# Bidirectional gated delta rule and gated linear attention layer, with projections

A Trainium2 kernel in Tile, and a series of changes to it. Each change is traced through the code, then its result is given.

The kernel normalises and transposes `x` into high and low halves `hh` and `hl`, and projects it on TensorE with weights that are split the same way. For each of eight heads, `gdn_project` makes q, k and v, `gdn_inverse` inverts the triangular block matrices into `um`, and `gdn_scan` walks eight 128-token blocks in both directions, carrying a state `S[d]` and summing outputs in two PSUM banks. A gated linear attention branch, gates and the output projection follow. Tiles live in pools whose tags have fixed slot counts, and Tile derives the semaphores and slot waits from the accesses. `keep_in_program_order` fixes the order of table loads and chosen activations on ScalarE.

## The inputs

The reference program's inputs, by name, type and shape:

~~~text
x: float32 [1, 1024, 1024]
ln_pre_w: float32 [1, 1024]
w_in: float32 [1, 1024, 9280]
conv_w: float32 [1, 5, 3072]
a_log_fwd: float32 [1, 8]
a_log_bwd: float32 [1, 8]
dt_bias_fwd: float32 [1, 8]
dt_bias_bwd: float32 [1, 8]
gdn_norm_w: float32 [1, 128]
w_proj_gdn: float32 [1, 1024, 1024]
gk_w2_fwd: float32 [1, 16, 512]
gk_b2_fwd: float32 [1, 512]
gk_w2_bwd: float32 [1, 16, 512]
gk_b2_bwd: float32 [1, 512]
gla_norm_w: float32 [1, 256]
w_proj_gla: float32 [1, 1024, 1024]
w_out: float32 [1, 1024, 1024]
ln_post_w: float32 [1, 1024]
~~~

## The kernel

This version passes the check below. Parts that the changes do not touch are left out, as marked.

~~~python
from contextlib import ExitStack, contextmanager
import concourse.bass as bass
import concourse.tile as tile
from concourse import mybir
from concourse._compat import with_exitstack
from concourse.act_sets import SETS
F32 = mybir.dt.float32
F32R = mybir.dt.float32r
AF = mybir.ActivationFunctionType
ALU = mybir.AluOpType
P = 128
T = 1024
D = 1024
NT = T // P
KD = D // P
KH = KD // 2
HA = 8
HB = 4
EPS = 1e-6
C_Z = 3072
C_AB = 4096
C_QB = 4128
C_KB = 4640
C_VB = 5152
C_GB = 6176
C_R = 7200
C_GA = 7232
C_GBT = 8256
WRAW, WSPLIT, XS, XP = 2, 4, 4, 2
A_BUFS = (2, 3, 3)
A_ORDER = (1, 0, 2)
X_POOL = (1, 3, 5, 7)
LO_POOL = "azqv"
GA_AHEAD, GA_HEAD = 2, 2
GDN_FILL = [0, 0, 0, 0, 0, 0, 0, 13]
GLA_FILL = [1, 1, 1]
EXP_LN = [t.name for t in SETS].index("natural_log_exp_and_others")
SILU = [t.name for t in SETS].index("silu_and_others")
SQRT = [t.name for t in SETS].index("sqrt_and_others")
P_HEAD = 100000
P_Z = 115000
P_Y = 10000
P_DT = 12000
P_FILL = 10000000
CONSTS = {}
def const_array():
# ... lines 47 to 53 left out
    parts["il"] = f(k >= i)
    parts["su"] = f(k > i)
    parts["sl"] = f(k < i)
    cf = np.where(i >= 64, f((k >= 64) & (k <= i)), -f((k > i) & (k <= 63)))
# ... lines 58 to 67 left out
    for n, a in parts.items():
        CONSTS[n] = (off, a.shape[1])
        off += a.shape[1]
    return np.ascontiguousarray(np.concatenate(list(parts.values()), 1), dtype=np.float32)
@with_exitstack
def layer_kernel(
# ... lines 74 to 78 left out
):
# ... lines 80 to 83 left out
    PS = bass.MemoryType.PSUM
    const = ctx.enter_context(tc.tile_pool(name="const", bufs=1))
    small = ctx.enter_context(tc.tile_pool(name="small", bufs=2))
    wpool = ctx.enter_context(tc.tile_pool(name="wpool", bufs=2))
    gpool = ctx.enter_context(tc.tile_pool(name="gpool", bufs=2))
    hpool = ctx.enter_context(tc.tile_pool(name="hpool", bufs=1))
    dram = ctx.enter_context(tc.tile_pool(name="dram", bufs=1, space=bass.MemoryType.DRAM))
    pj = ctx.enter_context(tc.tile_pool(name="pj", bufs=2, space=PS))
    pg = ctx.enter_context(tc.tile_pool(name="pg", bufs=2, space=PS))
    psc = ctx.enter_context(tc.tile_pool(name="psc", bufs=1, space=PS))
    pacc = ctx.enter_context(tc.tile_pool(name="pacc", bufs=1, space=PS))
    @contextmanager
    def at(priority):
        before = tc.cur_priority
        tc.cur_priority = priority
        yield
        tc.cur_priority = before
    def bank(pool, tag, name):
        return pool.tile([P, 512], F32, tag=tag, name=name)
    def pool_mul(o, a, b):
        nc.vector.tensor_tensor(o, a, b, op=ALU.mult)
    def pool_add(o, a, b):
        nc.vector.tensor_tensor(o, a, b, op=ALU.add)
    def half(t):
        return slice(t * 512, t * 512 + 512)
    def by128(t):
        return t.rearrange("p (n i) -> p n i", i=P)
    def mm3(ps, lh, ll, rh, rl, n):
        steps = [(a, b, k) for k in range(n) for a, b in ((lh, rh), (lh, rl), (ll, rh))]
        for s, (a, b, k) in enumerate(steps):
            nc.tensor.matmul(ps, lhsT=a(k), rhs=b(k), start=(s == 0), stop=(s == len(steps) - 1))
    gdn_w = const.tile([P, 1], F32, name="gdn_w")
    gla_w = const.tile([P, 2], F32, name="gla_w")
    eps_t = {}
    for n, e in (("e6", EPS), ("eq", EPS * EPS * P), ("one", 1.0)):
        eps_t[n] = const.tile([P, 1], F32, name=f"eps_{n}")
        nc.gpsimd.memset(eps_t[n], e)
    hh = [hpool.tile([P, KD, 512], F32R, name=f"hh{i}") for i in range(2)]
    hl = [hpool.tile([P, KD, 512], F32R, name=f"hl{i}") for i in range(2)]
    oa_d, ob_d = (dram.tile([P, KD, T], F32, name=f"o{n}_d") for n in "ab")
    eg_d = dram.tile([2, HA, T], F32, name="eg_d")
    cr_d = dram.tile([HA, 2, T], F32, name="cr_d")
    z_d = dram.tile([P, HA, T], F32, name="z_d")
    r_d = dram.tile([32, T], F32, name="r_d")
    r3_d = dram.tile([2, 3, 17, T], F32, name="r3_d")
    w3_d = dram.tile([2, 3, 17, HB, 2, P], F32, name="w3_d")
    gt_d = [dram.tile([P, KD, T], F32, name=f"gt_d{i}") for i in range(2)]
    def split(src, hi, lo):
        nc.scalar.copy(hi, src)
        nc.vector.tensor_tensor(lo, src, hi.bitcast(F32), op=ALU.subtract)
    def load_w(src, cols, name, g):
        n = sum(w for _, w, _ in cols)
        kn = 512 // n
        raw = wpool.tile([P, kn, n], F32, tag="wraw", name=f"raw_{name}_{g}", bufs=WRAW)
# ... lines 138 to 140 left out
        hi = wpool.tile([P, kn, n], F32R, tag="whi", name=f"hi_{name}_{g}", bufs=WSPLIT)
        lo = wpool.tile([P, kn, n], F32R, tag="wlo", name=f"lo_{name}_{g}", bufs=WSPLIT)
# ... lines 143 to 154 left out
    def plan_gates(place, n):
        gate_at[place] = [left.pop(0) for _ in range(min(n, len(left)))]
        plan.extend(gate_of(i) for i in gate_at[place])
# ... lines 158 to 176 left out
    def load_ahead():
        while len(loaded) < min(used[0] + WSPLIT, len(halves)):
            n_, src_, cols_, g_ = halves[len(loaded)]
            loaded.append(load_w(src_, cols_, n_, g_))
    def next_w(name, g):
        u = used[0]
        assert halves[u][0] == name and halves[u][3] == g, (halves[u], name)
        load_ahead()
        used[0] += 1
        return loaded[u]
    def project_tokens(name, th, evac):
# ... lines 188 to 199 left out
        for b in range(2):
            evac(b, ps[b])
    def piece(ps, hi, lo, src, th, g, kn, cols=slice(0, 512)):
        for k in range(kn):
            kk = g * kn + k
            for a, b in ((hi, src[0]), (hi, src[1]), (lo, src[0])):
                nc.tensor.matmul(ps[:, cols], lhsT=a[:, k, :], rhs=b[th][:, kk, cols],
                                 start=kk == 0 and a is hi and b is src[0],
                                 stop=kk == KD - 1 and a is lo)
    def project(name, evac, src=None):
        ps = [bank(pj, "pj", f"pj_{name}_{th}") for th in range(2)]
        for g in range(2):
            hi, lo = next_w(name, g)
            for th in range(2):
                piece(ps[th], hi, lo, src or (hh, hl), th, g, KH)
        for th in range(2):
            evac(th, ps[th])
    def in_steps(name, ps, gn):
        w = [next_w(name, g) for g in range(gn)]
        def step(th, cols):
            for g in range(gn):
                piece(ps[th], *w[g], (hh, hl), th, g, KD // gn, cols)
        return [lambda th=th, c=c: step(th, slice(c, c + 256)) for th in range(2) for c in (0, 256)]
    def project_out(name, dst):
        def evac(th, ps):
            for c in range(2):
                g_ = gpool.tile([P, 256], F32, tag="gt", name=f"g{name}_{th}_{c}")
                nc.scalar.copy(g_, ps[:, 256 * c:256 * c + 256])
                nc.sync.dma_start(dst[:, half(th)][:, 256 * c:256 * c + 256], g_)
        project(name, evac)
    def gates(place):
        for i in gate_at[place]:
            project_out(f"t{i}", gt_d[i // KD][:, i % KD])
    mconst_cm = tc.tile_pool(name="mconst", bufs=1)
# ... lines 234 to 236 left out
    call = mconst.tile([P, CONSTS["su"][0]], F32, name="call")
    cw = mconst.tile([P, 24, 5], F32, name="cw")
    def cst(n):
        o, w = CONSTS[n]
        return call[:, o:o + w]
# ... lines 242 to 245 left out
    def table(n):
        tc.keep_in_program_order(nc.scalar.add_instruction(mybir.InstLoadActFuncSet(
            name=nc.get_next_instruction_name(), engine=mybir.EngineType.Activation, ins=[], outs=[],
            act_func_set_id=n)))
    def exp_ln_table():
        table(EXP_LN)
    table(SQRT)
    with tc.tile_pool(name="xpool", bufs=2) as xpool:
        xt = [xpool.tile([P, D], F32, tag="xt", name=f"xt{t}", bufs=NT) for t in range(NT)]
        wpre = xpool.tile([P, D], F32, tag="wpre", name="wpre", bufs=1)
        cwn = xpool.tile([5, 3 * D], F32, name="cwn", tag="cwn", bufs=1)
# ... lines 257 to 262 left out
        def stats(t):
            sq = xpool.tile([P, D], F32, tag="xq", name=f"sq{t}")
            ss, r = (xpool.tile([P, 1], F32, tag=n, name=f"{n}{t}", bufs=NT) for n in ("ssx", "rx"))
            i = nc.scalar.activation(sq, xt[t], AF.Square, accum_out=ss)
            if t < 4:
                tc.keep_in_program_order(i)
            tc.keep_in_program_order(nc.scalar.activation(r, ss, AF.Sqrt, bias=eps_t["e6"][:, 0:1], scale=1.0 / D))
            nc.vector.reciprocal(r, r)
            r_x[t] = r
        pts = {}
        def scaled(t):
            xs = xpool.tile([P, D], F32, tag="xs", name=f"xs{t}", bufs=XS)
            if t in X_POOL:
                nc.gpsimd.tensor_tensor(xs, xt[t], wpre, op=ALU.mult)
                nc.vector.tensor_scalar(xs, xs, r_x[t], None, op0=ALU.mult)
            else:
                nc.vector.scalar_tensor_tensor(xs, xt[t], r_x[t], wpre, op0=ALU.mult, op1=ALU.mult)
            pts[t] = [bank(*((psc, f"s{g}") if t % 2 else (pg, "g")), f"pt{t}_{g}") for g in range(2)]
            for g in range(2):
                for j in range(4):
                    k = 4 * g + j
                    nc.tensor.transpose(pts[t][g][:, j * P:(j + 1) * P], xs[:, k * P:(k + 1) * P], ident)
        def halves_of(t):
            for g in range(2):
                sl = (slice(None), slice(4 * g, 4 * g + 4), slice((t % 4) * P, (t % 4 + 1) * P))
                split(by128(pts[t][g]), hh[t // 4][sl], hl[t // 4][sl])
# ... lines 289 to 307 left out
        ps_sm = [pacc.tile([64, 512], F32, tag=f"o{th}", name=f"pj_sm_{th}") for th in range(2)]
# ... lines 309 to 319 left out
    SC = [P, 2, HA, NT]
    be = mconst.tile(SC, F32, name="be")
    nb = mconst.tile(SC, F32, name="nb")
    ev = mconst.tile([P, 2, 3, HA, NT], F32, name="ev")
    nE = mconst.tile(SC, F32, name="nE")
    def scan_gates(pool):
        ta_, tb_, tc_ = (pool.tile([P, 512], F32, tag="t2", name=f"scr{i}", bufs=4) for i in range(3))
        part = lambda t, o, n: t[:, o * P:(o + n) * P]
        v4 = lambda t: t.rearrange("p (d h n) -> p d h n", h=HA, n=NT)
        alog = tc_[:, 0:2 * HA].rearrange("p (d h) -> p d h", h=HA)
        dtb = tc_[:, 2 * HA:4 * HA].rearrange("p (d h) -> p d h", h=HA)
        for d, (al, dt) in enumerate(((a_log_fwd, dt_bias_fwd), (a_log_bwd, dt_bias_bwd))):
            nc.scalar.dma_start(alog[:, d, :], al.broadcast_to([P, HA]))
            nc.scalar.dma_start(dtb[:, d, :], dt.broadcast_to([P, HA]))
        smT = pool.tile([64, T], F32, tag="osq", name="smT", bufs=1)
        msk = pool.tile([P, 4, P], F32, tag="t2", name="msk", bufs=4)
        nc.scalar.dma_start(msk[:, 0:2], consts[:, CONSTS["su"][0]:CONSTS["su"][0] + 2 * P].rearrange("p (d i) -> p d i", d=2))
        nc.scalar.dma_start(msk[:, 2:4], consts[:, o_c:o_c + 260].rearrange("p (d i) -> p d i", d=2)[:, :, :P])
        strict, mid = ([msk[:, 2 * q + d] for d in range(2)] for q in range(2))
        ones = part(tb_, 3, 1)
        nc.gpsimd.memset(ones, 1.0)
        for th in range(2):
            nc.vector.tensor_copy(smT[:, half(th)], ps_sm[th])
        nc.sync.dma_start(r_d, smT[0:32])
        pab = bank(pg, "g", "pab")
# ... lines 345 to 350 left out
        av = v4(part(tb_, 0, 1))
        nc.vector.tensor_tensor(av, ab[:, 0:2], dtb.unsqueeze(3).broadcast_to(SC), op=ALU.add)
        sp = v4(part(tb_, 1, 1))
        lb = v4(part(tc_, 1, 1))
        for o, v in ((sp, av), (lb, ab[:, 2:4])):
            nc.scalar.activation(o, v, AF.Abs)
            nc.scalar.activation(o, o, AF.Exp, scale=-1.0)
            nc.scalar.activation(o, o, AF.Ln, bias=eps_t["one"][:, 0:1])
        nc.vector.scalar_tensor_tensor(fl(sp), fl(av), 0.0, fl(sp), op0=ALU.max, op1=ALU.add)
        nc.vector.scalar_tensor_tensor(fl(lb), fl(ab[:, 2:4]), 0.0, fl(lb), op0=ALU.min, op1=ALU.subtract)
        nc.scalar.activation(be, lb, AF.Exp)
        nc.scalar.activation(alog, alog, AF.Exp)
        lg = v4(part(tb_, 2, 1))
        nc.vector.tensor_tensor(lg, sp, alog.unsqueeze(3).broadcast_to(SC), op=ALU.mult)
        nc.vector.tensor_scalar(lg, lg, -1.0, None, op0=ALU.mult)
        psg = bank(pg, "g", "psg")
        for d in range(2):
            rhs = lg[:, d].rearrange("p h n -> p (h n)")
            for q, m in enumerate((mask[d], strict[d], ones)):
                o = (d * 3 + q) * 64
                nc.tensor.matmul(psg[:, o:o + 64], lhsT=m, rhs=rhs, start=True, stop=True)
            o = 384 + d * 64
            nc.tensor.matmul(psg[:, o:o + 64], lhsT=mid[d], rhs=rhs, start=True, stop=True)
        nc.scalar.activation(ev, psg[:, :384].rearrange("p (d q h n) -> p d q h n", d=2, q=3, h=HA), AF.Exp)
        nc.vector.tensor_scalar(nE, ev[:, :, 0], -1.0, None, op0=ALU.mult)
        cm = part(ta_, 0, 1)
        nc.vector.tensor_scalar(cm, psg[:, 384:512], 16.0, None, op0=ALU.mult)
        nc.vector.tensor_tensor(fl(nb), fl(lb), cm, op=ALU.subtract)
        peg = bank(pg, "g", "peg")
        for d in range(2):
            nc.tensor.transpose(peg[:64, d * P:(d + 1) * P], ev[:, d, 0].rearrange("p h n -> p (h n)"), ident)
            nc.tensor.transpose(peg[:64, (2 + d) * P:(3 + d) * P], cm[:, d * 64:d * 64 + 64], ident)
        eg = pool.tile([64, 4, P], F32, tag="t2", name="eg", bufs=4)
# ... lines 384 to 388 left out
    def finish(o_ps, wcol, rs, zs, o, dst, kc):
        pool_mul(zs, rs, zs)
        for sl, ps in o_ps:
            nc.vector.scalar_tensor_tensor(o[:, sl], ps, wcol, zs[:, sl], op0=ALU.mult, op1=ALU.mult)
        nc.sync.dma_start(dst[:, kc], o)
    def rs_of(sq, pair, lhsT, eps, name, banks):
        for i, b in enumerate(banks):
            pm = bank(*b, f"pm_{name}_{i}")
            if pair is None:
                nc.tensor.matmul(pm, lhsT=lhsT, rhs=sq[:, half(i)], start=True, stop=True)
            else:
                split(sq[:, half(i)], *pair)
                nc.tensor.matmul(pm, lhsT=lhsT, rhs=pair[0], start=True, stop=False)
                nc.tensor.matmul(pm, lhsT=lhsT, rhs=pair[1], start=False, stop=True)
            nc.scalar.activation(sq[:, half(i)], pm, AF.Ln, bias=eps_t[eps][:, 0:1])
        return nc.scalar.activation(sq, sq, AF.Exp, scale=-0.5)
    U = 2 * NT
    FW, BW = slice(0, NT), slice(NT, U)
    B32 = lambda b: slice(32 * b, 32 * b + 32)
    H64 = (slice(0, 64), slice(64, 128))
    def gdn_project(h, pool):
        a = [pool.tile([P, T], F32, tag=f"a{j}", name=f"{'qkv'[j]}{h}", bufs=A_BUFS[j]) for j in range(3)]
        silu = lambda t: tc.keep_in_program_order(nc.scalar.activation(t, t, AF.Silu))
        for j in A_ORDER:
            xp = pool.tile([P, T + 4], F32, tag="xp", name=f"xp{j}_{h}", bufs=XP)
            nc.gpsimd.memset(xp[:, 0:2], 0.0)
            nc.gpsimd.memset(xp[:, T + 2:T + 4], 0.0)
            evac = lambda th, ps: nc.scalar.copy(xp[:, 2 + th * 512:2 + th * 512 + 512], ps)
            if h == 0 and j == A_ORDER[0]:
                evac(0, ps_a[0])
                for i in range(2, 4):
                    a_steps[i]()
                evac(1, ps_a[1])
            else:
                project(f"a{j}_{h}", evac)
            ct = j * 8 + h
            if j == 0:
                nc.scalar.mul(a[j], xp[:, 0:T], cw[:, ct, 0:1])
            else:
                nc.vector.tensor_scalar(a[j], xp[:, 0:T], cw[:, ct, 0:1], None, op0=ALU.mult)
            for k in range(1, 5):
                nc.vector.scalar_tensor_tensor(a[j], xp[:, k:k + T], cw[:, ct, k:k + 1], a[j], op0=ALU.mult, op1=ALU.add)
            if h == 0 and j == A_ORDER[0]:
                table(SILU)
                silu(a[j])
                exp_ln_table()
        if h == 0:
            table(SILU)
            for j in A_ORDER[1:]:
                silu(a[j])
            exp_ln_table()
            with at(P_FILL):
                project_out("z0", z_d[:, 0])
            return a
        project_out(f"z{h}", z_d[:, h])
        zs[h - 1] = gdn_z(h - 1, pool)
        table(SILU)
        for t in a + [zs[h - 1]]:
            silu(t)
        exp_ln_table()
        return a
    zs = {}
    def gla_stacks(pool):
        t2 = lambda n, dt=F32: pool.tile([64, 512], dt, tag="t2", name=n, bufs=4)
        w2 = t2("w2")
        nc.gpsimd.memset(w2, 0.0)
        zero = t2("zero")
        nc.gpsimd.memset(zero, 0.0)
        for d, (w, b) in enumerate(((gk_w2_fwd, gk_b2_fwd), (gk_w2_bwd, gk_b2_bwd))):
            nc.sync.dma_start(w2[32 * d:32 * d + 16, :], w[0])
            nc.sync.dma_start(w2[32 * d + 16:32 * d + 17, :], b)
        wh, wl = t2("w2h", F32R), t2("w2l", F32R)
        split(w2, wh, wl)
        heads = lambda t: t.rearrange("r (h c) -> r h c", h=HB)
        for d in range(2):
            rows = slice(32 * d, 32 * d + 17)
            for i, w in enumerate((wh, wh, wl)):
                nc.sync.dma_start(w3_d[d, i, :, :, d], heads(w[rows].bitcast(F32)))
                nc.sync.dma_start(w3_d[d, i, :, :, 1 - d], heads(zero[0:17]))
        for th in range(2):
            r = t2(f"r{th}")
            nc.gpsimd.memset(r, 1.0)
            for d in range(2):
                nc.sync.dma_start(r[32 * d:32 * d + 16], r_d[16 * d:16 * d + 16, half(th)])
            rh, rl = t2(f"r{th}h", F32R), t2(f"r{th}l", F32R)
            split(r, rh, rl)
            for d in range(2):
                for i, a in enumerate((rh, rl, rh)):
                    nc.sync.dma_start(r3_d[d, i, :, half(th)], a[32 * d:32 * d + 17].bitcast(F32))
    def gdn_z(h, pool):
        z = pool.tile([P, T], F32, tag="zs", name=f"zs{h}", bufs=1)
        nc.sync.dma_start(z, z_d[:, h])
        return z
    def gdn_decay(h, pool):
        dt = pool.tile([P, U, P], F32, tag="dt", name=f"dt{h}", bufs=2)
        nc.sync.dma_start(dt.rearrange("p u i -> p (u i)"),
                          cr_d[h:h + 1].rearrange("h d t -> h (d t)").broadcast_to([P, 2 * T]))
        for d in range(2):
            s = 1 - 2 * d
            us = slice(d * NT, (d + 1) * NT)
            nc.gpsimd.affine_select(dt[:, us], dt[:, us], pattern=[[0, NT], [s, P]], compare_op=ALU.is_ge,
                                    fill=-1e30, base=0, channel_multiplier=-s)
            for n in range(NT):
                nc.scalar.activation(dt[:, d * NT + n], dt[:, d * NT + n], AF.Exp, bias=nb[:, d, h, n:n + 1])
        return dt
    def gdn_inverse(h, pool, sm, qkv, dt):
        qT, kT, vT = qkv
        t2 = lambda n, shape: pool.tile(shape, F32, tag="t2", name=f"{n}{h}", bufs=4)
        ktok = pool.tile([P, T], F32, tag="ktok", name=f"ktok{h}", bufs=2)
        vtok = vT
        n2 = sm.tile([P, NT], F32, tag="n2", name=f"n2_{h}")
        for g in range(2):
            pk = bank(pg, "g", f"pk{h}_{g}")
            for j in range(4):
                n = 4 * g + j
                nc.tensor.transpose(pk[:, j * P:(j + 1) * P], kT[:, n * P:(n + 1) * P], ident)
            nc.scalar.copy(ktok[:, half(g)], pk)
            for j in range(4):
                n = 4 * g + j
                sq = pk[:, j * P:(j + 1) * P]
                nc.scalar.activation(sq, sq, AF.Square, accum_out=n2[:, n:n + 1])
        rk2 = sm.tile([P, NT], F32, tag="rk2", name=f"rk2_{h}")
        nk = sm.tile([P, NT], F32, tag="nk", name=f"nk_{h}")
        nc.vector.tensor_scalar(n2, n2, EPS, None, op0=ALU.add)
        nc.vector.reciprocal(rk2, n2)
        c1 = sm.tile([P, 2, NT], F32, tag="c1", name=f"c1_{h}")
        c2 = sm.tile([P, 2, NT], F32, tag="c2", name=f"c2_{h}")
        nc.vector.tensor_tensor(c1, be[:, :, h], rk2.unsqueeze(1).broadcast_to([P, 2, NT]), op=ALU.mult)
        nc.vector.tensor_tensor(c2, c1, ev[:, :, 1, h], op=ALU.mult)
        um = pool.tile([P, U, P], F32, tag="um", name=f"um{h}", bufs=2)
        for g in range(2):
            pk = bank(pg, "g", f"pgr{h}_{g}")
            for j in range(4):
                ns = slice((4 * g + j) * P, (4 * g + j + 1) * P)
                nc.tensor.matmul(pk[:, j * P:(j + 1) * P], lhsT=kT[:, ns], rhs=kT[:, ns], start=True, stop=True)
            for j in range(4):
                n = 4 * g + j
                for d in range(2):
                    u = d * NT + n
                    nc.vector.scalar_tensor_tensor(um[:, u], pk[:, j * P:(j + 1) * P], rk2[:, n:n + 1], dt[:, u],
                                                   op0=ALU.mult, op1=ALU.mult)
        ul = t2("ul", [P, 32, U])
        uc = t2("uc", [P, NT, 32])
        for b in range(4):
            nc.scalar.copy(ul[B32(b), :, FW], um[B32(b), FW, B32(b)].rearrange("p u i -> p i u"))
            nc.vector.transpose(uc[B32(b)], um[B32(b), BW, B32(b)])
        nc.vector.tensor_copy(ul[:, :, BW], uc.rearrange("p u i -> p i u"))
        ul2 = pool.tile([P, 32, 32], F32, tag="ul2", name=f"ulb{h}", bufs=1)
        nc.vector.transpose(ul2, ul.unsqueeze(2).broadcast_to([P, 32, 2, U]))
        yl = t2("yl", [P, 32, 16])
        nc.gpsimd.dma_start(yl.rearrange("p r s -> p (r s)"), consts[:, o_y:o_y + 512])
        for i in range(31, 0, -1):
            for par in range(2):
# ... lines 542 to 545 left out
                tmp = sm.tile([P, 31 * 8], F32, tag=f"tmp{par}", name=f"tmp{h}_{i}_{par}", bufs=1)
                tv = tmp[:, :i * w_].rearrange("p (r s) -> p r s", s=w_)
                yv = yl.rearrange("p r (s e) -> p e r s", e=2)[:, par, :, s0:]
                nc.vector.tensor_tensor(tv, ul2[:, i, 0:i].unsqueeze(2).broadcast_to([P, i, w_]),
                                        yv[:, i].unsqueeze(1).broadcast_to([P, i, w_]), op=ALU.mult)
                nc.vector.tensor_tensor(yv[:, 0:i], yv[:, 0:i], tv, op=ALU.subtract)
        yt = t2("yt", [P, 16, 32])
        nc.vector.tensor_copy(yt, yl.rearrange("p r s -> p s r"))
        yt2 = t2("ytb", [P, 16, 2, 16])
        nc.vector.transpose(yt2.rearrange("p s h u -> p (s h u)"), yt.rearrange("p s r -> p (s r)"))
        yq = t2("yq", [P, U, 32])
        nc.vector.tensor_copy(yq.rearrange("p u (s h) -> p s h u", h=2), yt2)
        xq = t2("xq", [P, U, 32])
        nc.vector.transpose(xq.rearrange("p u i -> p (u i)"), yq.rearrange("p u i -> p (u i)"))
        ysrc = lambda d: yq if d == 0 else xq
        xsrc = lambda d: xq if d == 0 else yq
        us_of = (FW, BW)
        for d in range(2):
            for b in range(4):
                nc.scalar.copy(um[B32(b), us_of[d], B32(b)], ysrc(d)[B32(b), us_of[d], :])
        xa = t2("xa", [P, NT, 64])
        nc.gpsimd.memset(xa, 0.0)
        nc.vector.tensor_copy(xa[B32(0), :, 0:32], xq[B32(0), FW, :])
# ... lines 569 to 573 left out
        for d in range(2):
            for a, e in pairs[d]:
                for n in range(NT):
                    u = d * NT + n
                    nc.tensor.matmul(p1[B32(e), n * 32:n * 32 + 32], lhsT=um[B32(a), u, B32(e)],
                                     rhs=xsrc(d)[B32(a), u, :], start=True, stop=True)
        p1s = t2("p1s", [P, NT, 32])
        nc.vector.tensor_scalar(p1s.rearrange("p n i -> p (n i)"), p1[:, :256], -1.0, None, op0=ALU.mult)
        py = bank(pg, "g", f"py_{h}")
        for d in range(2):
            for a, e in pairs[d]:
                for n in range(NT):
                    u = d * NT + n
                    nc.tensor.matmul(py[B32(a), n * 32:n * 32 + 32], lhsT=p1s[B32(e), n, :],
                                     rhs=um[B32(e), u, B32(e)], start=True, stop=True)
        px = bank(pg, "g", f"px_{h}")
        for d, e in ((0, 1), (1, 2)):
            for n in range(NT):
                u = d * NT + n
                nc.tensor.matmul(px[B32(e), n * 32:n * 32 + 32], lhsT=um[B32(e), u, B32(e)],
                                 rhs=p1s[B32(e), n, :], start=True, stop=True)
        v32 = lambda ps: ps[:, :256].rearrange("p (n i) -> p n i", i=32)
        for d in range(2):
            for a, e in pairs[d]:
                (nc.vector.tensor_copy, nc.scalar.copy)[d](um[B32(a), us_of[d], B32(e)], v32(py)[B32(a)])
        nc.vector.tensor_copy(xa[B32(1), :, 0:32], v32(px)[B32(1)])
        nc.vector.tensor_copy(xa[B32(2), :, 32:64], v32(px)[B32(2)])
        p2 = bank(pg, "g", f"p2_{h}")
        for d in range(2):
            a, e = H64[d], H64[1 - d]
            for n in range(NT):
                nc.tensor.matmul(p2[e, n * 64:n * 64 + 64], lhsT=um[a, d * NT + n, e], rhs=xa[a, n, :],
                                 start=True, stop=True)
        p2s = t2("p2s", [P, NT, 64])
        nc.scalar.mul(p2s.rearrange("p n i -> p (n i)"), p2, -1.0)
        p3 = bank(pg, "g", f"p3_{h}")
        for d in range(2):
            a, e = H64[d], H64[1 - d]
            for n in range(NT):
                nc.tensor.matmul(p3[a, n * 64:n * 64 + 64], lhsT=p2s[e, n, :], rhs=um[e, d * NT + n, e],
                                 start=True, stop=True)
        for d in range(2):
            a, e = H64[d], H64[1 - d]
            (nc.vector.tensor_copy, nc.scalar.copy)[d](um[a, us_of[d], e], p3[a].rearrange("p (n i) -> p n i", i=64))
        tc.keep_in_program_order(nc.scalar.activation(nk, n2, AF.Ln))
        nc.scalar.activation(nk, nk, AF.Exp, scale=0.5)
        for g in range(2):
            pv = bank(pg, "g", f"pv{h}_{g}")
            for j in range(4):
                n = 4 * g + j
                nc.tensor.transpose(pv[:, j * P:(j + 1) * P], vT[:, n * P:(n + 1) * P], ident)
            nc.vector.tensor_tensor(by128(vtok[:, half(g)]), by128(pv),
                                    nk[:, 4 * g:4 * g + 4].unsqueeze(2).broadcast_to([P, 4, P]), op=ALU.mult)
        for g in range(2):
            pk = bank(pg, "g", f"pkq{h}_{g}")
            for j in range(4):
                ns = slice((4 * g + j) * P, (4 * g + j + 1) * P)
                nc.tensor.matmul(pk[:, j * P:(j + 1) * P], lhsT=kT[:, ns], rhs=qT[:, ns], start=True, stop=True)
            for d in range(2):
                us = slice(d * NT + 4 * g, d * NT + 4 * g + 4)
                nc.vector.tensor_tensor(dt[:, us], by128(pk), dt[:, us], op=ALU.mult)
        return dt, um, ktok, vtok, rk2, c2
    def gdn_scan(h, pool, sm, qkv, dt, um, ktok, vtok, rk2, c2):
        qT, kT, _ = qkv
        qes = []
        for d in range(2):
            qe = pool.tile([P, T], F32, tag="qe", name=f"qe{d}_{h}", bufs=2)
            nc.sync.dma_start(qe, eg_d[d, h:h + 1, :].broadcast_to([P, T]))
            nc.vector.tensor_tensor(qe, qe, qT, op=ALU.mult)
            qes.append(qe)
        osq = pool.tile([P, T], F32, tag="osq", name=f"osq{h}", bufs=1)
        nc.scalar.activation(osq, qT, AF.Square, scale=P * EPS ** 0.5)
        po = [bank(pacc, f"o{g}", f"po{h}_{g}") for g in range(2)]
        po_n = lambda n: po[n // 4][:, (n % 4) * P:(n % 4 + 1) * P]
        S = [None, None]
# ... lines 649 to 653 left out
        def add_o(n, lhsT, rhs):
            b = n // 4
            count[b] += 1
            nc.tensor.matmul(po_n(n), lhsT=lhsT, rhs=rhs, start=count[b] == 1, stop=count[b] == len(todo[b]))
        for s in range(NT):
            un = [(0, s), (1, NT - 1 - s)]
            pc = [bank(psc, f"s{d}", f"psc{h}_{d}_{s}") for d in range(2)]
            r, vn, vd = [None] * 2, [None] * 2, [None] * 2
            for d, n in un:
                ns = slice(n * P, (n + 1) * P)
                if s == 0:
                    r[d] = vtok[:, ns]
                else:
                    nc.tensor.matmul(pc[d][:, 0:P], lhsT=kT[:, ns], rhs=S[d], start=True, stop=True)
                    r[d] = sm.tile([P, P], F32, tag=f"r{d}", name=f"r{h}_{d}_{s}", bufs=1)
                    nc.vector.scalar_tensor_tensor(r[d], pc[d][:, 0:P], nE[:, d, h, n:n + 1], vtok[:, ns],
                                                   op0=ALU.mult, op1=ALU.add)
            for d, n in un:
                nc.tensor.matmul(pc[d][:, P:2 * P], lhsT=um[:, d * NT + n], rhs=r[d], start=True, stop=True)
                if s < NT - 1:
                    vd[d] = sm.tile([P, P], F32, tag=f"vd{d}", name=f"vd{h}_{d}_{s}", bufs=1)
                    nc.vector.tensor_scalar(vd[d], pc[d][:, P:2 * P], c2[:, d, n:n + 1], None, op0=ALU.mult)
                vn[d] = sm.tile([P, P], F32, tag=f"vn{d}", name=f"vn{h}_{d}_{s}", bufs=1)
                nc.scalar.mul(vn[d], pc[d][:, P:2 * P], rk2[:, n:n + 1])
            S0 = list(S)
            if s < NT - 1:
                for d, n in un:
                    ns = slice(n * P, (n + 1) * P)
                    nc.tensor.matmul(pc[d][:, 2 * P:3 * P], lhsT=ktok[:, ns], rhs=vd[d], start=True, stop=True)
                    S[d] = sm.tile([P, P], F32, tag=f"S{d}", name=f"S{h}_{d}_{s}")
                    if s == 0:
                        nc.vector.tensor_copy(S[d], pc[d][:, 2 * P:3 * P])
                    else:
                        nc.vector.scalar_tensor_tensor(S[d], S0[d], ev[:, d, 2, h, n:n + 1], pc[d][:, 2 * P:3 * P],
                                                       op0=ALU.mult, op1=ALU.add)
            for d, n in un:
                ns = slice(n * P, (n + 1) * P)
                if s > 0:
                    add_o(n, S0[d], qes[d][:, ns])
                add_o(n, vn[d], dt[:, d * NT + n])
        if h == HA - 1:
            zs[h] = gdn_z(h, pool)
            table(SILU)
            tc.keep_in_program_order(nc.scalar.activation(zs[h], zs[h], AF.Silu))
            exp_ln_table()
        o = pool.tile([P, T], F32, tag="qe", name=f"o{h}", bufs=2)
# ... lines 700 to 704 left out
    with tc.tile_pool(name="gdn", bufs=1) as pool, tc.tile_pool(name="gdns", bufs=2) as sm:
        scan_gates(pool)
        o128 = mconst.tile([P, P], F32, name="o128")
        nc.gpsimd.memset(o128, 1.0 / 128)
        with at(P_HEAD):
            dt = gdn_decay(0, pool)
        qkv = gdn_project(0, pool)
        for h in range(HA):
            with at(P_HEAD * (h + 1) + P_Y):
                inv = gdn_inverse(h, pool, sm, qkv, dt)
            if h < HA - 1:
                with at(P_HEAD * (h + 1) + P_DT):
                    dt = gdn_decay(h + 1, pool)
            cur = qkv
            with at(P_FILL + P_HEAD * (h + 1)):
                if h < HA - 1:
# ... lines 721 to 729 left out
    def gla_project(h, pool):
        qk = [pool.tile([P, T], F32, tag=f"qk{j}", name=f"qk{j}_b{h}", bufs=1) for j in range(2)]
        project(f"q{h}", lambda th, ps: nc.scalar.mul(qk[0][:, half(th)], ps, P ** -0.5))
        project(f"k{h}", lambda th, ps: nc.vector.tensor_copy(qk[1][:, half(th)], ps))
        return qk
    def gla_values(h, pool):
        vt = pool.tile([P, NT, 256], F32, tag="vt", name=f"vt{h}", bufs=1)
        for th in range(2):
            def evac(b, ps):
                n = 4 * th + 2 * b
                (nc.scalar.copy, nc.vector.tensor_copy)[b](vt[:, n:n + 2].rearrange("p n e -> p (n e)"), ps)
            project_tokens(f"v{h}_{th}", th, evac)
        return vt
    def gla_gates(h, pool):
        gs = pool.tile([P, 2, T], F32, tag="gs", name=f"gs{h}", bufs=1)
        for e in range(2):
            project(f"g{h}_{e}", lambda th, ps: nc.scalar.copy(gs[:, e, half(th)], ps))
        return gs
    def gla_t8(h, pool, n):
        return pool.tile([P, U, P], F32, tag="t8", name=f"{n}{h}", bufs=4)
    def gla_decay(h, pool, sm, r3, w3):
        gk = gla_t8(h, pool, "gk")
        for g in range(4):
# ... lines 753 to 757 left out
            e = sm.tile([P, 512], F32, tag="ge", name=f"ge{h}_{g}")
# ... lines 759 to 764 left out
    def gla_keys(h, pool, sm, gk, qk, cg):
        qT, kT = qk
        qq, kk = gla_t8(h, pool, "qq"), gla_t8(h, pool, "kk")
        ex = sm.tile([P, U, 2], F32, tag="ex", name=f"ex{h}")
        for d in range(2):
            for n0, cnt in ((0, 3), (3, 3), (6, 2)):
# ... lines 771 to 777 left out
                e1 = sm.tile([P, 3 * P], F32, tag="e1", name=f"e1_{h}_{d}_{n0}")
                e2 = sm.tile([P, 3 * P], F32, tag="e2", name=f"e2_{h}_{d}_{n0}", bufs=1)
# ... lines 780 to 786 left out
        cd = sm.tile([P, U], F32, tag="cd", name=f"cd{h}")
# ... lines 788 to 797 left out
        am = pool.tile([P, NT, P], F32, tag="am", name=f"am_b{h}", bufs=1)
        for g in range(4):
# ... lines 800 to 805 left out
            ta = sm.tile([P, 2, 2, P], F32, tag="ta", name=f"ta{h}_{g}")
# ... lines 807 to 809 left out
    def gla_scan(h, pool, sm, o256, vt, gs, qq, kk, cd, ktok, am):
        sb = pool.tile([P, U, 256], F32, tag="sb", name=f"sb{h}", bufs=1)
# ... lines 812 to 827 left out
        for g in range(2):
# ... lines 829 to 841 left out
            ob_tile = lambda e, n, dt=F32: pool.tile([P, 512], dt, tag=f"ob{e}", name=f"ob{h}_{g}_{n}", bufs=1)
            sq = [pool.tile([P, 512], F32, tag=f"sq{e}", name=f"sq{e}_{h}_{g}", bufs=1) for e in range(2)]
# ... lines 844 to 851 left out
    late_cm = tc.tile_pool(name="late", bufs=2 * GA_AHEAD, side="right")
    late = late_cm.__enter__()
    gates_a = []
    def gate_a(m, where, tag="ga", bufs=2 * GA_AHEAD):
        ga = []
        for th in range(2):
            g_ = where.tile([P, 512], F32, tag=tag, name=f"ga{m}_{th}", bufs=bufs)
            nc.sync.dma_start(g_, gt_d[0][:, m, half(th)])
            i = nc.scalar.activation(g_, g_, AF.Sigmoid)
            tc.keep_in_program_order(i)
            ga.append(g_)
        return ga
    with tc.tile_pool(name="gla", bufs=1) as pool, tc.tile_pool(name="glas", bufs=2) as sm:
        r3 = pool.tile([102, T], F32R, name="r3")
        nc.scalar.dma_start(r3.bitcast(F32), r3_d.rearrange("d i r t -> (d i r) t"))
        w3 = pool.tile([102, HB * 256], F32R, name="w3")
        nc.scalar.dma_start(w3.bitcast(F32), w3_d.rearrange("d i r h e c -> (d i r) (h e c)"))
        o256 = pool.tile([P, P], F32R, name="o256")
        one = gpool.tile([P, 256], F32, name="one", tag="gt")
        nc.gpsimd.memset(one, 1.0 / 256)
        nc.gpsimd.tensor_copy(o256, one[:, :P])
        cg = pool.tile([P, 2, 130], F32, name="cg")
# ... lines 874 to 892 left out
        def load_pair(dst, src, pool, tag):
            for k in range(KD):
                for th in range(2):
                    st = pool.tile([P, 512], F32, tag=tag, name=f"st_{k}_{th}", bufs=2)
                    nc.scalar.dma_start(st, src[:, k, half(th)])
                    split(st, dst[0][th][:, k, :], dst[1][th][:, k, :])
        load_pair((hh, hl), oa_d, sm, "ge")
    mconst_cm.__exit__(None, None, None)
    fp = ctx.enter_context(tc.tile_pool(name="fp", bufs=1))
# ... lines 902 to 905 left out
        def evac_a(th, ps):
            with at(0):
                nc.vector.tensor_tensor(ga[th], ga[th], ps, op=ALU.mult)
            nc.sync.dma_start(gt_d[0][:, m, half(th)], ga[th])
        project(f"y0_{m}", evac_a)
    late_cm.__exit__(None, None, None)
    big = lambda n, dt=F32R: fp.tile([P, KD, 512], dt, tag="ob", name=n, bufs=4)
# ... lines 913 to 916 left out
    def load_wo(c, hi, lo):
        for k in range(KD):
            raw = wpool.tile([P, 512], F32, tag="wraw", name=f"raw_o{c}_{k}", bufs=WRAW)
            nc.sync.dma_start(raw, wov[:, k, c * 512:(c + 1) * 512])
            split(raw, hi[:, k, :], lo[:, k, :])
        wo[c] = hi, lo
    for m in range(KD):
        def evac_b(th, ps):
            ya = fp.tile([P, 512], F32, tag="ya", name=f"ya{m}_{th}", bufs=2)
            nc.sync.dma_start(ya, gt_d[0][:, m, half(th)])
            gb = fp.tile([P, 512], F32, tag="gb", name=f"gb{m}_{th}", bufs=2)
            nc.sync.dma_start(gb, gt_d[1][:, m, half(th)])
            nc.scalar.activation(gb, gb, AF.Sigmoid)
            nc.vector.tensor_tensor(gb, gb, ps, op=ALU.mult)
            pool_add(gb, gb, ya)
            split(gb, hh[th][:, m, :], hl[th][:, m, :])
        project(f"y1_{m}", evac_b, ob)
        if m == 0:
            load_wo(0, *[fp.tile([P, KD, 512], F32R, name=f"wo0_{i}") for i in range(2)])
    load_wo(1, big("wo1_0"), big("wo1_1"))
    o0 = big("o0", F32)
    xr = fp.tile([P, 4, D], F32, tag="ob", name="xr", bufs=4)
    wpost = fp.tile([P, D], F32, name="wpost")
    nc.scalar.dma_start(wpost, ln_post_w.broadcast_to([P, D]))
    ss = const.tile([P, 2, NT], F32, name="ss_out")
    def out_piece(t, c, cols, pool, tag):
        th, tt = t // 4, slice((t % 4) * P, (t % 4 + 1) * P)
        ps = pool.tile([P, 512], F32, tag=tag, name=f"pout{t}_{c}_{cols.start}")[:, :cols.stop - cols.start]
        mm3(ps, lambda k: hh[th][:, k, tt], lambda k: hl[th][:, k, tt],
            lambda k: wo[c][0][:, k, cols], lambda k: wo[c][1][:, k, cols], KD)
        return ps
    def squares(ps, acc, name):
        junk = fp.tile([P, 512], F32, tag="gb", name=f"oj{name}", bufs=2)
        nc.scalar.activation(junk[:, :ps.shape[-1]], ps, AF.Square, accum_out=acc)
# ... lines 951 to 955 left out
    for t in range(NT):
        xv = xr[:, t % 4, :]
        nc.sync.dma_start(xv, x[t * P:(t + 1) * P, :])
        ot = fp.tile([P, 512], F32, tag="ya", bufs=2, name=f"ot{t}")
# ... lines 960 to 967 left out
        r = small.tile([P, 1], F32, tag="rx", name=f"ro{t}")
# ... lines 969 to 973 left out
_INS = ['x', 'ln_pre_w', 'w_in', 'conv_w', 'a_log_fwd', 'a_log_bwd', 'dt_bias_fwd', 'dt_bias_bwd',
        'gdn_norm_w', 'w_proj_gdn', 'gk_w2_fwd', 'gk_b2_fwd', 'gk_w2_bwd', 'gk_b2_bwd',
        'gla_norm_w', 'w_proj_gla', 'w_out', 'ln_post_w']
_OUTS = [((1, 1024, 1024), 'float32')]
def kernel(**inputs):
# ... lines 979 to 987 left out
    for name, a in given.items():
        arrays[f"in_{name}_dram"] = a
        args.append(nc.dram_tensor(f"in_{name}_dram", a.shape, _mybir.dt.from_np(a.dtype), kind="ExternalInput").ap())
    for i, (shape, dtype) in enumerate(_OUTS):
        dt = _mybir.dt.from_np(_np.dtype(dtype))
        args.append(nc.dram_tensor(f"out_{i}_dram", shape, dt, kind="ExternalOutput").ap())
# ... lines 994 to 998 left out
~~~

## The check

Each version is built for the chip and then run in the instruction-level simulator with its race detector on. The run must end, and the outputs must be finite and agree with the reference within bounds. A version can fail by a data race (a PSUM bank conflict among them), a semaphore race, a deadlock, NaN or inf, wrong values, a read of memory that it has not written, or a refusal by the build. The simulator fills memory that was never written with NaN and refuses most reads of bytes that still belong to an earlier tile. Tile gives a tile its slot at its first write; tiles of one tag take their slots in the order in which the code first writes them, while other ready work may be reordered; a deadlock over slots is found when the kernel is built.

## Change 1, to the kernel above

~~~diff
--- before.py
+++ after.py
@@ -632,8 +632,8 @@
             for d in range(2):
                 us = slice(d * NT + 4 * g, d * NT + 4 * g + 4)
                 nc.vector.tensor_tensor(dt[:, us], by128(pk), dt[:, us], op=ALU.mult)
-        return dt, um, ktok, vtok, rk2, c2
-    def gdn_scan(h, pool, sm, qkv, dt, um, ktok, vtok, rk2, c2):
+        return dt, um, ktok, vtok, c1, c2
+    def gdn_scan(h, pool, sm, qkv, dt, um, ktok, vtok, c1, c2):
         qT, kT, _ = qkv
         qes = []
         for d in range(2):
@@ -674,7 +674,7 @@
                     vd[d] = sm.tile([P, P], F32, tag=f"vd{d}", name=f"vd{h}_{d}_{s}", bufs=1)
                     nc.vector.tensor_scalar(vd[d], pc[d][:, P:2 * P], c2[:, d, n:n + 1], None, op0=ALU.mult)
                 vn[d] = sm.tile([P, P], F32, tag=f"vn{d}", name=f"vn{h}_{d}_{s}", bufs=1)
-                nc.scalar.mul(vn[d], pc[d][:, P:2 * P], rk2[:, n:n + 1])
+                nc.scalar.mul(vn[d], pc[d][:, P:2 * P], c1[:, d, n:n + 1])
             S0 = list(S)
             if s < NT - 1:
                 for d, n in un:
~~~

The change returns `c1` from `gdn_inverse` in place of `rk2`, and `gdn_scan` scales `vn[d]` by the per-direction column of `c1`. Two things are to be checked: whether `c1` keeps its values in its slot of `sm` until the last `vn[d]` of the head is written, and whether the factors `be` and `rk2` each enter the product of `vn[d]` and `dt` exactly once.

`c1` is one `[P, 2, NT]` tile per head under tag `c1` of `sm`, a pool with `bufs=2`. `gdn_inverse` writes it once, and the 16 `vn[d]` writes of a head now read it as `[P, 1]` columns. These reads are accesses of the tile, so its release waits for them; the tile of head h+2 is the first that needs its slot. The values stay in place.

`be` is `Exp` of `lb`, and `nb` is `lb` minus `cm`. `gdn_decay` passes each block of `dt` through `Exp` with `bias=nb[:, d, h, n:n + 1]`, so `dt` already carries `be` on its source-token partition. `c1` is `be` times `rk2`. `add_o(n, vn[d], dt[:, d * NT + n])` contracts over that partition, so each source token enters with `be` squared times `rk2`.

`be` is a sigmoid, below 1: a token with 0.5 contributes half of what it should. The other term, from `S0[d]`, comes through `vd[d]` and `c2`, with `be` once. The two are summed in one bank at unequal scales, so the output values are wrong.

Verdict: it gives wrong values.

Result: the version gave wrong values.

~~~text
output 0 (1, 1024, 1024): relative error 1.462e-01 (under 2e-2 is asked for); farthest at (0, 337, 230): 8.294275283813477 for 18.166683197021484
~~~

## Change 2, to the kernel above

~~~diff
--- before.py
+++ after.py
@@ -332,10 +332,11 @@
             nc.scalar.dma_start(alog[:, d, :], al.broadcast_to([P, HA]))
             nc.scalar.dma_start(dtb[:, d, :], dt.broadcast_to([P, HA]))
         smT = pool.tile([64, T], F32, tag="osq", name="smT", bufs=1)
-        msk = pool.tile([P, 4, P], F32, tag="t2", name="msk", bufs=4)
-        nc.scalar.dma_start(msk[:, 0:2], consts[:, CONSTS["su"][0]:CONSTS["su"][0] + 2 * P].rearrange("p (d i) -> p d i", d=2))
-        nc.scalar.dma_start(msk[:, 2:4], consts[:, o_c:o_c + 260].rearrange("p (d i) -> p d i", d=2)[:, :, :P])
-        strict, mid = ([msk[:, 2 * q + d] for d in range(2)] for q in range(2))
+        stl = pool.tile([P, 2, P], F32, tag="stl", name="stl", bufs=1)
+        nc.scalar.dma_start(stl, consts[:, CONSTS["su"][0]:CONSTS["su"][0] + 2 * P].rearrange("p (d i) -> p d i", d=2))
+        mid = pool.tile([P, 2, 130], F32, tag="t2", name="mid", bufs=4)
+        nc.scalar.dma_start(mid, consts[:, o_c:o_c + 260].rearrange("p (d i) -> p d i", d=2))
+        strict = [stl[:, d] for d in range(2)]
         ones = part(tb_, 3, 1)
         nc.gpsimd.memset(ones, 1.0)
         for th in range(2):
@@ -370,7 +371,7 @@
                 o = (d * 3 + q) * 64
                 nc.tensor.matmul(psg[:, o:o + 64], lhsT=m, rhs=rhs, start=True, stop=True)
             o = 384 + d * 64
-            nc.tensor.matmul(psg[:, o:o + 64], lhsT=mid[d], rhs=rhs, start=True, stop=True)
+            nc.tensor.matmul(psg[:, o:o + 64], lhsT=mid[:, d, :P], rhs=rhs, start=True, stop=True)
         nc.scalar.activation(ev, psg[:, :384].rearrange("p (d q h n) -> p d q h n", d=2, q=3, h=HA), AF.Exp)
         nc.vector.tensor_scalar(nE, ev[:, :, 0], -1.0, None, op0=ALU.mult)
         cm = part(ta_, 0, 1)
@@ -407,7 +408,7 @@
     B32 = lambda b: slice(32 * b, 32 * b + 32)
     H64 = (slice(0, 64), slice(64, 128))
     def gdn_project(h, pool):
-        a = [pool.tile([P, T], F32, tag=f"a{j}", name=f"{'qkv'[j]}{h}", bufs=A_BUFS[j]) for j in range(3)]
+        a = [pool.tile([P, T], F32, tag=f"a{j}", name=f"{'qkv'[j]}{h}", bufs=2) for j in range(3)]
         silu = lambda t: tc.keep_in_program_order(nc.scalar.activation(t, t, AF.Silu))
         for j in A_ORDER:
             xp = pool.tile([P, T + 4], F32, tag="xp", name=f"xp{j}_{h}", bufs=XP)
@@ -488,8 +489,6 @@
             us = slice(d * NT, (d + 1) * NT)
             nc.gpsimd.affine_select(dt[:, us], dt[:, us], pattern=[[0, NT], [s, P]], compare_op=ALU.is_ge,
                                     fill=-1e30, base=0, channel_multiplier=-s)
-            for n in range(NT):
-                nc.scalar.activation(dt[:, d * NT + n], dt[:, d * NT + n], AF.Exp, bias=nb[:, d, h, n:n + 1])
         return dt
     def gdn_inverse(h, pool, sm, qkv, dt):
         qT, kT, vT = qkv
@@ -513,20 +512,25 @@
         nc.vector.reciprocal(rk2, n2)
         c1 = sm.tile([P, 2, NT], F32, tag="c1", name=f"c1_{h}")
         c2 = sm.tile([P, 2, NT], F32, tag="c2", name=f"c2_{h}")
+        tc.keep_in_program_order(nc.scalar.activation(nk, n2, AF.Ln))
+        bias = sm.tile([P, 2, NT], F32, tag="bias", name=f"bias_{h}")
+        nc.vector.tensor_tensor(bias, nb[:, :, h], nk.unsqueeze(1).broadcast_to([P, 2, NT]), op=ALU.subtract)
         nc.vector.tensor_tensor(c1, be[:, :, h], rk2.unsqueeze(1).broadcast_to([P, 2, NT]), op=ALU.mult)
         nc.vector.tensor_tensor(c2, c1, ev[:, :, 1, h], op=ALU.mult)
+        for g in range(2):
+            for d in range(2):
+                for n in range(4 * g, 4 * g + 4):
+                    u = d * NT + n
+                    nc.scalar.activation(dt[:, u], dt[:, u], AF.Exp, bias=bias[:, d, n:n + 1])
         um = pool.tile([P, U, P], F32, tag="um", name=f"um{h}", bufs=2)
         for g in range(2):
             pk = bank(pg, "g", f"pgr{h}_{g}")
             for j in range(4):
                 ns = slice((4 * g + j) * P, (4 * g + j + 1) * P)
                 nc.tensor.matmul(pk[:, j * P:(j + 1) * P], lhsT=kT[:, ns], rhs=kT[:, ns], start=True, stop=True)
-            for j in range(4):
-                n = 4 * g + j
-                for d in range(2):
-                    u = d * NT + n
-                    nc.vector.scalar_tensor_tensor(um[:, u], pk[:, j * P:(j + 1) * P], rk2[:, n:n + 1], dt[:, u],
-                                                   op0=ALU.mult, op1=ALU.mult)
+            for d in range(2):
+                us = slice(d * NT + 4 * g, d * NT + 4 * g + 4)
+                nc.vector.tensor_tensor(um[:, us], by128(pk), dt[:, us], op=ALU.mult)
         ul = t2("ul", [P, 32, U])
         uc = t2("uc", [P, NT, 32])
         for b in range(4):
@@ -615,8 +619,7 @@
         for d in range(2):
             a, e = H64[d], H64[1 - d]
             (nc.vector.tensor_copy, nc.scalar.copy)[d](um[a, us_of[d], e], p3[a].rearrange("p (n i) -> p n i", i=64))
-        tc.keep_in_program_order(nc.scalar.activation(nk, n2, AF.Ln))
-        nc.scalar.activation(nk, nk, AF.Exp, scale=0.5)
+        tc.keep_in_program_order(nc.scalar.activation(nk, nk, AF.Exp, scale=0.5))
         for g in range(2):
             pv = bank(pg, "g", f"pv{h}_{g}")
             for j in range(4):
@@ -632,8 +635,8 @@
             for d in range(2):
                 us = slice(d * NT + 4 * g, d * NT + 4 * g + 4)
                 nc.vector.tensor_tensor(dt[:, us], by128(pk), dt[:, us], op=ALU.mult)
-        return dt, um, ktok, vtok, rk2, c2
-    def gdn_scan(h, pool, sm, qkv, dt, um, ktok, vtok, rk2, c2):
+        return dt, um, ktok, vtok, c2
+    def gdn_scan(h, pool, sm, qkv, dt, um, ktok, vtok, c2):
         qT, kT, _ = qkv
         qes = []
         for d in range(2):
@@ -674,7 +677,7 @@
                     vd[d] = sm.tile([P, P], F32, tag=f"vd{d}", name=f"vd{h}_{d}_{s}", bufs=1)
                     nc.vector.tensor_scalar(vd[d], pc[d][:, P:2 * P], c2[:, d, n:n + 1], None, op0=ALU.mult)
                 vn[d] = sm.tile([P, P], F32, tag=f"vn{d}", name=f"vn{h}_{d}_{s}", bufs=1)
-                nc.scalar.mul(vn[d], pc[d][:, P:2 * P], rk2[:, n:n + 1])
+                nc.scalar.copy(vn[d], pc[d][:, P:2 * P])
             S0 = list(S)
             if s < NT - 1:
                 for d, n in un:
~~~

The change moves the `Exp` of `dt` into `gdn_inverse` with the log of `n2` in its bias, drops `rk2` from `um` and `vn`, splits `msk` into `stl` and `mid`, and gives each `a` tag two slots. Two things are to be checked: whether `um` and `add_o` each receive the factor `rk2` exactly once, and whether two slots suffice for `a1` and `a2` across heads.

`nk` takes `Ln` of `n2` after `EPS` is added, and `bias` is `nb[:, :, h]` minus `nk`. `Exp` with that bias turns each of the 16 blocks of `dt` into decay times `be` divided by `n2`; entries filled with -1e30 become 0. `um` is `by128(pk)` times `dt`, so `rk2` enters once, on the same source-token partition. The same `dt` then meets `vn[d]`, a plain copy, in `add_o`: once again. `vd[d]` reads PSUM and `c2`, which holds `rk2` through `c1`. The later `Exp` overwrites `nk` only after `bias` has read it.

k and v of head h are last read in `gdn_scan`, by `rhs=S[d]` matmuls and `r[d]`. These need head h's `um`, `nE` and state. `zs` of head h is loaded in `gdn_project(h + 1)`, whose tiles hold the other slot. No read of head h waits on a tile of head h+2 or on an activation pinned after one, so the slots of head h come free.

`mid` replaces `msk` as fourth tile in the four `t2` slots. `stl` costs 1 KiB and `bias` 128 bytes, against 8 KiB given up.

Verdict: it passes the check.

Result: the version passed the check.

## Change 3, on top of change 2

~~~diff
--- before.py
+++ after.py
@@ -26,8 +26,7 @@
 C_R = 7200
 C_GA = 7232
 C_GBT = 8256
-WRAW, WSPLIT, XS, XP = 2, 4, 4, 2
-A_BUFS = (2, 3, 3)
+WRAW, WSPLIT, XS, XP = 2, 4, 4, 3
 A_ORDER = (1, 0, 2)
 X_POOL = (1, 3, 5, 7)
 LO_POOL = "azqv"
@@ -489,6 +488,8 @@
             us = slice(d * NT, (d + 1) * NT)
             nc.gpsimd.affine_select(dt[:, us], dt[:, us], pattern=[[0, NT], [s, P]], compare_op=ALU.is_ge,
                                     fill=-1e30, base=0, channel_multiplier=-s)
+            for n in range(NT):
+                nc.scalar.activation(dt[:, d * NT + n], dt[:, d * NT + n], AF.Exp, bias=nb[:, d, h, n:n + 1])
         return dt
     def gdn_inverse(h, pool, sm, qkv, dt):
         qT, kT, vT = qkv
~~~

The change raises `XP` to three, deletes `A_BUFS`, and has `gdn_decay` apply `Exp` with bias `nb` to every block of `dt`. Two things are to be checked: whether the pools fit in SBUF with a third `xp` slot, and whether each block of `dt` has passed through `Exp` exactly once, with the full bias, when `um` is formed.

The kernel fits with eight `a` slots of 4 KiB. The version it starts from has six, which frees 8 KiB, and spends 1 KiB on `stl` and 128 bytes on `bias`; a third `xp` slot of `T + 4` floats adds just over 4 KiB. The sum stays below the kernel's, and `gdn_project` says `bufs=2`, so `A_BUFS` is not needed there.

`gdn_decay` now applies `Exp` with `nb`, which leaves finite decays and 0 in masked places. `gdn_inverse` still applies `Exp` with `bias`, so each block passes twice. The row added to `-cm` in the first exponent has been consumed; the second exponent is a small number plus `lb`, `-cm` and minus the log of `n2`. A masked 0 becomes e to the bias, and a kept decay is replaced by a factor in which `-cm`, a sum of decay logs, is no longer cancelled.

`um` takes these factors, and `ul2` is its diagonal blocks. The loop from `i` = 31 down writes `tmp` as `ul2` times `yl` and subtracts it from `yl`, so each step multiplies by another such factor. The products outgrow fp32 in `tmp`.

Verdict: it produces NaN or inf.

Result: the version produced NaN or inf.

~~~text
NonfiniteError: tmp0_28_1_1024 has 3 nonfinite elements, 0.08370535714285714%
~~~

## Change 4, on top of change 2

~~~diff
--- before.py
+++ after.py
@@ -26,8 +26,7 @@
 C_R = 7200
 C_GA = 7232
 C_GBT = 8256
-WRAW, WSPLIT, XS, XP = 2, 4, 4, 2
-A_BUFS = (2, 3, 3)
+WRAW, WSPLIT, XS, XP = 2, 4, 4, 3
 A_ORDER = (1, 0, 2)
 X_POOL = (1, 3, 5, 7)
 LO_POOL = "azqv"
~~~

The change raises `XP`, the slot count of tag `xp`, from two to three and deletes the constant `A_BUFS`. Two things are to be checked: whether the `gdn` pool, with a third `xp` slot beside `stl` and two slots for each `a` tag, fits in SBUF, and whether no remaining line reads `A_BUFS`.

`xp` is a `[P, T + 4]` fp32 tile, 1028 floats or 4112 bytes per partition, and `bufs=XP` now reserves three. The kernel fits in SBUF with two, three and three slots of 4 KiB for the `a` tags. The version it starts from reserves two each, which frees 8 KiB, and adds 1 KiB for `stl` and 128 bytes for the two `bias` slots. The third `xp` slot takes just over 4 KiB of what is left, so the pools need about 2.9 KiB less than the kernel's.

Each `xp` tile is also fully written before it is read: two memsets cover columns 0 to 1 and 1026 to 1027, and the two evacuations cover 2 to 1025. The new slot therefore exposes no stale or unwritten column to the five taps.

`A_BUFS[j]` supplied the slot counts in `gdn_project`. That line in the version it starts from reads `bufs=2`, so the deleted name is not looked up there. `WRAW, WSPLIT, XS, XP = 2, 4, 4, 3` still unpacks four values into four names.

Verdict: it passes the check.

Result: the version passed the check.

## Change 5, to the kernel above

~~~diff
--- before.py
+++ after.py
@@ -407,7 +407,7 @@
     B32 = lambda b: slice(32 * b, 32 * b + 32)
     H64 = (slice(0, 64), slice(64, 128))
     def gdn_project(h, pool):
-        a = [pool.tile([P, T], F32, tag=f"a{j}", name=f"{'qkv'[j]}{h}", bufs=A_BUFS[j]) for j in range(3)]
+        a = [pool.tile([P, T], F32, tag=f"a{j}", name=f"{'qkv'[j]}{h}", bufs=2) for j in range(3)]
         silu = lambda t: tc.keep_in_program_order(nc.scalar.activation(t, t, AF.Silu))
         for j in A_ORDER:
             xp = pool.tile([P, T + 4], F32, tag="xp", name=f"xp{j}_{h}", bufs=XP)
~~~

The change gives each of the tags `a0`, `a1` and `a2` two slots in `gdn_project`, where `A_BUFS` gave two, three and three. Two things are to be checked: whether every new `a1` or `a2` tile gets a slot from readers that do not wait on it, and whether the order fixed by `keep_in_program_order` leaves those readers free to finish.

k of head h is read by the transposes and matmuls of `gdn_inverse` and, last, by `lhsT=kT[:, ns], rhs=S[d]` in `gdn_scan`. v lives on as `vtok` until `r[d]` of step 7. With two slots, the tiles of head h+2 take those of head h. The last readers need `um`, `nE`, `S[d]` and `psc` banks of head h, none of which comes from `gdn_project(h + 2)`. Head h+1 holds the other slot, and heads 0 and 1 take free slots, so the chain has a start.

The SiLUs of head h+2 are traced after `Ln` into `nk` of head h+1, which reads sums over k of head h+1, already in its slot. The same SiLU list ends with `zs[h - 1]`, a tag with one slot: for head h+2 it loads `zs` of head h+1, which waits for `finish` to read `zs` of head h with the completed output banks. The kernel thus already lets head h's scan end before that list does. The readers finish first and the slots return.

Verdict: it passes the check.

Result: the version passed the check.

## Change 6, to the kernel above

~~~diff
--- before.py
+++ after.py
@@ -674,7 +674,7 @@
                     vd[d] = sm.tile([P, P], F32, tag=f"vd{d}", name=f"vd{h}_{d}_{s}", bufs=1)
                     nc.vector.tensor_scalar(vd[d], pc[d][:, P:2 * P], c2[:, d, n:n + 1], None, op0=ALU.mult)
                 vn[d] = sm.tile([P, P], F32, tag=f"vn{d}", name=f"vn{h}_{d}_{s}", bufs=1)
-                nc.scalar.mul(vn[d], pc[d][:, P:2 * P], rk2[:, n:n + 1])
+                nc.scalar.copy(vn[d], pc[d][:, P:2 * P])
             S0 = list(S)
             if s < NT - 1:
                 for d, n in un:
~~~

The change writes `vn[d]` in `gdn_scan` as a plain copy of the PSUM product, where it was scaled by `rk2`. Two things are to be checked: whether the product of `vn[d]` and `dt` in `add_o` still carries the factor `rk2` once, and whether the state update through `vd[d]` and `c2` keeps a scale consistent with that output.

`gdn_decay` forms `dt` as `Exp` with bias `nb`, and `nb` is `lb` minus `cm`: `dt` holds the decay and `be`. `gdn_inverse` then multiplies it by the products of unnormalised `kT` and `qT`. `rk2`, the reciprocal of `n2`, goes into `um` and `c1`, but not into `dt`. The scale in `nc.scalar.mul(vn[d], ...)` was where the output product received it; with a plain copy, `add_o(n, vn[d], dt[:, d * NT + n])` carries it zero times. `vtok` is multiplied by `nk`, the root of `n2`, so one key norm from `kT` and one from `vtok` both stay in the sum.

`vd[d]` is written from the same PSUM product with `c2`, and `c2` is `be` times `rk2` times `ev`. The state is therefore still divided by `n2`, and `add_o(n, S0[d], qes[d][:, ns])` brings it in at the right scale.

The same bank adds the two terms. The within-block one is too large or small by `n2` of each source token, a sum of 128 squares. A per-token norm of the total cannot undo a factor that differs by source, so the values are wrong.

Verdict: it gives wrong values.

Result: the version gave wrong values.

~~~text
output 0 (1, 1024, 1024): relative error 2.357e-01 (under 2e-2 is asked for); farthest at (0, 634, 1023): 1.970083236694336 for 26.268310546875
~~~

## Change 7, on top of change 4

~~~diff
--- before.py
+++ after.py
@@ -618,7 +618,8 @@
         for d in range(2):
             a, e = H64[d], H64[1 - d]
             (nc.vector.tensor_copy, nc.scalar.copy)[d](um[a, us_of[d], e], p3[a].rearrange("p (n i) -> p n i", i=64))
-        tc.keep_in_program_order(nc.scalar.activation(nk, nk, AF.Exp, scale=0.5))
+        tc.keep_in_program_order(nc.scalar.activation(nk, n2, AF.Ln))
+        nc.scalar.activation(nk, nk, AF.Exp, scale=0.5)
         for g in range(2):
             pv = bank(pg, "g", f"pv{h}_{g}")
             for j in range(4):
~~~

The change computes `Ln` of `n2` into `nk` a second time before the `Exp` of `nk`, and pins that `Ln` instead of the `Exp` with `keep_in_program_order`. Two things are to be checked: whether `n2` still holds the same sums when the second `Ln` reads it, and whether the unpinned `Exp` runs under a table set that contains it.

`n2` receives its eight column sums from `accum_out`, then `EPS` is added in place, and `reciprocal` and the first `Ln` read it. The kernel itself takes `Ln` of `n2` at this very line, after the inversion, so the code between leaves the sums intact. The tag `n2` has two slots: head h+1 takes the other one, and head h+2 has to wait until the second `Ln`, now the last reader, is done. That `Ln` overwrites `nk` after `bias` has read the first result, an order Tile keeps as write after read, and it stores the same logs again.

`Exp` with `scale=0.5` reads `nk` and so follows the second `Ln` by data, pinned or not; `nk` becomes the root of `n2` for the `vtok` products. `exp_ln_table()` loads `natural_log_exp_and_others`, which holds both functions. Should the free `Exp` be placed beyond a later `table(SILU)`, the Trainium skill's page "ScalarE: Activation LUTs" states that a compiler pass puts a load before every activation that needs one. Its result is the same in either position, and the kernel leaves this `Exp` unpinned too.

Verdict: it passes the check.

Result: the version passed the check.
